# A change to a kernel

A Trainium2 kernel in Tile. Each change is traced through the code before it is run; then its result is given, and at the end why.

## The inputs

From the reference program:

~~~python
D_MODEL = 1024
BATCH = 1
SEQ = 1024
DEPTH = 1
DEC_BATCH = 1
DEC_SEQ = 64
PAST_LEN = 256
CHUNK = 64
Q_BLOCK = 128
HEAD_DIM = 64
FOX_HEADS = 4
DIFF_HEADS = 4
DIFF_DK = 32
DIFF_DV = 64
SB_HEADS = 4
GDN_HEADS = 4
GDN_DK = 64
GDN_DV = 64
CONV_WIDTH = 4
GDN_CHUNK = CHUNK
N_BRANCH = 4
BRANCH_W = 256
D_FF = -(-(8 * D_MODEL) // (3 * 256)) * 256
EPS = 1e-6
GDN_CONV_CH = GDN_HEADS * (2 * GDN_DK + GDN_DV)
FOX_COLS = 3 * FOX_HEADS * HEAD_DIM + FOX_HEADS
DIFF_COLS = 2 * DIFF_HEADS * 2 * DIFF_DK + DIFF_HEADS * DIFF_DV
SB_COLS = 3 * SB_HEADS * HEAD_DIM
GDN_COLS = GDN_CONV_CH + 2 * GDN_HEADS + GDN_HEADS * GDN_DV
GATE_COLS = N_BRANCH * D_MODEL
N_IN = FOX_COLS + DIFF_COLS + SB_COLS + GDN_COLS + GATE_COLS
SPLITS = (FOX_COLS, FOX_COLS + DIFF_COLS, FOX_COLS + DIFF_COLS + SB_COLS, FOX_COLS + DIFF_COLS + SB_COLS + GDN_COLS)
F32 = jnp.float32
kernel_name = 'hybrid_streaming_encoder_step'
_first_inputs = setup_inputs
_narrow_inputs = setup_inputs
~~~

The reference program's inputs, by name, type and shape:

~~~text
x_prompt: float32 [1, 1024, 1024]
x_sample: float32 [1, 64, 1024]
cache_fox_k: float32 [1, 1, 256, 4, 64]
cache_fox_v: float32 [1, 1, 256, 4, 64]
cache_fox_logf: float32 [1, 1, 256, 4]
cache_diff_k: float32 [1, 1, 256, 4, 64]
cache_diff_v: float32 [1, 1, 256, 4, 64]
cache_sb_k: float32 [1, 1, 256, 4, 64]
cache_sb_v: float32 [1, 1, 256, 4, 64]
state_gdn: float32 [1, 1, 4, 64, 64]
state_gdn_conv: float32 [1, 1, 3, 768]
norm1_g: float32 [1, 1024]
w_in: float32 [1, 1024, 7436]
b_fox_f: float32 [1, 4]
diff_lq1: float32 [1, 32]
diff_lk1: float32 [1, 32]
diff_lq2: float32 [1, 32]
diff_lk2: float32 [1, 32]
diff_subln_g: float32 [1, 64]
gdn_conv_w: float32 [1, 4, 768]
gdn_a_log: float32 [1, 4]
gdn_dt_bias: float32 [1, 4]
gdn_norm_g: float32 [1, 64]
w_branch: float32 [1, 4, 256, 1024]
w_out: float32 [1, 1024, 1024]
norm2_g: float32 [1, 1024]
w_ffn_gate: float32 [1, 1024, 2816]
w_ffn_up: float32 [1, 1024, 2816]
w_ffn_down: float32 [1, 2816, 1024]
final_norm_g: float32 [1024]
~~~

## The kernel

This version passes the check below. Parts that the changes do not touch are left out, as marked.

~~~python
import math
from contextlib import ExitStack
import concourse.bass as bass
import concourse.tile as tile
from concourse import mybir
from concourse.masks import make_identity
from concourse._compat import with_exitstack
F16 = mybir.dt.float16
BF16 = mybir.dt.bfloat16
F32 = mybir.dt.float32
AF = mybir.ActivationFunctionType
ALU = mybir.AluOpType
AX = mybir.AxisListType
PSUM = bass.MemoryType.PSUM
P = 128
D = 1024
KD = D // P
SEQ, SMP, PAST = 1024, 64, 256
T = SEQ + SMP
NT = 9
NH = 4
BW = 256
DFF = 2816
KF = DFF // P
EPS = 1e-6
OFF_FOX, OFF_DIFF, OFF_SB, OFF_GDN, OFF_GATE = 0, 772, 1540, 2308, 3340
OFF_ABZ = OFF_GDN + 768
PIECES = [(0, 364), (364, 364), (728, 360)]
WS = 32.0
IWS = 1.0 / WS
PS = 1024.0
IPS = 1.0 / PS
BIG = 1e30
LAM_INIT = 0.8 - 0.6 * math.exp(0.0)
HT = T // 2
GROUPS = (2, 4, 4, 4, 4, 4)
HSLOT = 6
PAIRED = (8, 0, 4, 1, 5, 2, 6, 3, 7)
QORD = (7, 6, 5, 4, 3, 2, 8, 1, 0)
FILL_SB, FILL_FOX, FILL_DIFF, FILL_GDN = 0.0143, 0.006, 0.0155, 8
def rows(t):
    return P if t < 8 else SMP
@with_exitstack
def tile_hybrid_encoder(ctx, tc, i, o):
    nc = tc.nc
    act, vec, gps, pe, sync = nc.scalar, nc.vector, nc.gpsimd, nc.tensor, nc.sync
    def acopy(out, in_, scale=1.0):
        return act.activation(out, in_, AF.Copy, scale=scale)
    def stt(out, in0, s, in1, op0, op1):
        return vec.scalar_tensor_tensor(out=out, in0=in0, scalar=s, in1=in1, op0=op0, op1=op1)
    def tt(out, in0, in1, op, eng=None):
        return (eng or vec).tensor_tensor(out=out, in0=in0, in1=in1, op=op)
    def ts(out, in0, s1, s2, op0, op1=None, eng=None):
        if op1 is None:
            return (eng or vec).tensor_scalar(out=out, in0=in0, scalar1=s1, scalar2=None, op0=op0)
        return (eng or vec).tensor_scalar(out=out, in0=in0, scalar1=s1, scalar2=s2, op0=op0, op1=op1)
    def bc(ap, shape):
        return ap.to_broadcast(shape)
    cp = ctx.enter_context(tc.tile_pool(name="const", bufs=1))
    gs_ = ExitStack()
    gs = gs_.enter_context(tc.tile_pool(name="gs", bufs=1, side="right"))
    up = ctx.enter_context(tc.tile_pool(name="u", bufs=1))
    wp = ctx.enter_context(tc.tile_pool(name="w", bufs=2, reuse_waits="tile"))
    pp_ = ExitStack()
    pp = pp_.enter_context(tc.tile_pool(name="ps", bufs=1, space=PSUM))
    def pd(name="pd"):
        return pp.tile([P, 512], F32, tag="d", name=name, bufs=2)
    def psc(name="psc"):
        return pp.tile([P, 512], F32, tag="s", name=name, bufs=3)
    def pso(name="pso"):
        return pp.tile([P, 512], F32, tag="o", name=name, bufs=1)
    def pgd(name="pgd"):
        return pp.tile([P, 512], F32, tag="g", name=name, bufs=2)
    ident = gs.tile([P, P], F32, name="ident")
    make_identity(nc, ident)
    identb = gs.tile([P, P], BF16, name="identb")
    vec.tensor_copy(identb, ident)
    mh = cp.tile([P, 1], F32, name="mh")
    vec.memset(mh, -0.5)
    mhb = gs.tile([P, 64], F32, name="mhb")
    vec.memset(mhb, -0.5)
    def afsel(t, cols, cm, base, op, fill):
        gps.affine_select(out=t, in_=t, compare_op=op, fill=fill, base=base, pattern=cols, channel_multiplier=cm)
    mk_fox = gs.tile([P, P], BF16, name="mk_fox")
    mk_sb = gs.tile([P, P], BF16, name="mk_sb")
    mk_diff = gs.tile([P, P], BF16, name="mk_diff")
# ... lines 87 to 91 left out
    vec.memset(mk_diff[0:64, 64:128], -BIG)
    def load_unit(parts, n, kk=8):
        with tc.high_priority():
            return load_unit_(parts, n, kk, wt("wh"), wt("wl"))
# ... lines 96 to 98 left out
    def wt(tag):
        pool = wp
        if w3:
            nwt[tag] = nwt.get(tag, 0) + 1
            if nwt[tag] % 3 == 0:
                pool = w3[0]
        return pool.tile([P, 8 * BW], F16, tag=tag, name=tag, bufs=2 if pool is wp else 1)
    def load_unit_(parts, n, kk, wh, wl, w32t=None):
        wh, wl = (a.rearrange("p (k c) -> p k c", k=8) for a in (wh, wl))
        for k0 in range(0, kk, 4):
            kn = min(4, kk - k0)
            w32 = w32t() if w32t else wp.tile([P, 4, BW], F32, tag="w32", name="w32", bufs=3)
# ... lines 111 to 121 left out
    def gemm_b(ps, n, xh, xl, tok, wu, N, ks=None):
        wh, wl = wu
        K = wh.shape[1] if ks is None else ks
        for k in range(K):
            a = xh[:, k, tok:tok + n]
            b = xl[:, k, tok:tok + n]
            pe.matmul(ps[:n, :N], lhsT=a, rhs=wh[:, k, :N], start=(k == 0), stop=False)
            pe.matmul(ps[:n, :N], lhsT=a, rhs=wl[:, k, :N], start=False, stop=False)
            pe.matmul(ps[:n, :N], lhsT=b, rhs=wh[:, k, :N], start=False, stop=(k == K - 1))
    def gemm_2(ps, n, xh, xl, tok, wa, wb, N):
        for k in range(KD):
            for x, q in ((xh, 0), (xh, 1), (xl, 0)):
                for h, w in enumerate((wa, wb)):
                    pe.matmul(ps[h * n:h * n + n, :N], lhsT=x[:, k, tok:tok + n], rhs=w[q][:, k, :N],
                              start=(k == 0 and x is xh and q == 0), stop=(k == KD - 1 and x is xl))
    def gemm_a(ps, wu, m0, xh, xl, off, n, K):
        wh, wl = wu
        for k in range(K):
            a = wh[:, k, m0:m0 + P]
            b = wl[:, k, m0:m0 + P]
            pe.matmul(ps[:, :n], lhsT=a, rhs=xh[:, k, off:off + n], start=(k == 0), stop=False)
            pe.matmul(ps[:, :n], lhsT=a, rhs=xl[:, k, off:off + n], start=False, stop=False)
            mm = pe.matmul(ps[:, :n], lhsT=b, rhs=xh[:, k, off:off + n], start=False, stop=(k == K - 1))
        return mm
    def rms_to(pool, xt, n, g_bc, outh, outl, tok):
        u32 = pool.tile([P, D], F32, tag="nu", name="u32", bufs=2)
        ss = pool.tile([P, 1], F32, tag="nss", name="ss", bufs=3)
        act.activation(u32[:n], xt[:n], AF.Square, accum_out=ss[:n])
        rs = pool.tile([P, 1], F32, tag="nrs", name="rs", bufs=3)
# ... lines 151 to 163 left out
    def xrows(t):
        return xp[t * P:(t + 1) * P] if t < 8 else xs
# ... lines 166 to 169 left out
    sp = sp_.enter_context(tc.tile_pool(name="sp", bufs=1, side="right", reuse_waits="tile"))
    pj = pj_.enter_context(tc.tile_pool(name="pj", bufs=1, side="right", reuse_waits="tile"))
    wa = wa_.enter_context(tc.tile_pool(name="wa", bufs=1, side="right", reuse_waits="tile"))
    u1 = up.tile([P, 2, KD, T], F16, tag="u", name="u1")
    uh, ul = u1[:, 0], u1[:, 1]
    with tc.tile_pool(name="n1", bufs=1, reuse_waits="tile") as n1:
        g1 = n1.tile([P, D], F32, name="g1")
        xts = []
        with tc.high_priority():
            for t in range(NT):
                xt = n1.tile([P, D], F32, tag="xt", name="xt", bufs=6)
                early = sync.dma_start(xt[:rows(t)], xrows(t))
                xts.append(xt)
                if t == 0:
                    sync.dma_start(g1, i["norm1_g"][0].partition_broadcast(P))
                    wua = load_unit_([(w_in, 0, OFF_ABZ, 264), (w_in, 0, OFF_FOX + 768, 4)], 268, 8,
                                     *(wa.tile([P, 8 * 268], F16, name="wa" + q) for q in "hl"),
                                     lambda: wa.tile([P, 4, 268], F32, tag="wa32", name="wa32", bufs=2))
# ... lines 188 to 192 left out
    KW = SEQ + PAST + SMP
    kd_ = {b: tc.dram_tile([KW, 1024 if b == "diff" else 512], F16, name="kd_" + b) for b in ("sb", "fox", "diff")}
    vd = {b: tc.dram_tile([KW, 512], F16, name="vd_" + b) for b in ("sb", "fox", "diff")}
    od = {b: tc.dram_tile([2, P, 2, T], F16, name="od_" + b) for b in ("sb", "fox")}
    gtd = {b: tc.dram_tile([D, T], F32, name="gtd_" + b) for b in ("sb", "fox", "diff", "gdn")}
    for b in ("diff", "gdn"):
        od[b] = tc.dram_tile([T, 512], F16, name="od_" + b)
    abf = gs.tile([P, NT, 12], F32, name="abf")
    vec.memset(abf, 0.0)
    gsm = gs.tile([P, 8], F32, name="gsm")
# ... lines 203 to 206 left out
    nega = gs.tile([P, 4], F32, name="nega")
    with tc.issue_after(early.ins):
        sync.dma_start(nega, i["gdn_a_log"][0].partition_broadcast(P))
    gnb = gs.tile([P, 64], F32, name="gnb")
# ... lines 211 to 213 left out
    wu = wua
    for t in range(NT):
        n = rows(t)
        ps = pd()
# ... lines 218 to 220 left out
        vec.tensor_scalar(out=abf[:n, t, 0:8], in0=ps[:n, 0:8], scalar1=IWS, scalar2=None, op0=ALU.mult)
        vec.tensor_scalar(out=abf[:n, t, 8:12], in0=ps[:n, 264:268], scalar1=IWS, scalar2=None, op0=ALU.mult)
        zt = pj.tile([P, BW], F32, tag="ev32", name="zt", bufs=4)
        acopy(zt[:n], ps[:n, 8:264], 0.5 * IWS)
        hp_.__exit__(None, None, None)
        zh = pj.tile([P, BW], F32, tag="ev32", name="zh", bufs=4)
# ... lines 227 to 232 left out
    fa = gs.tile([P, NT, 8], F32, name="fa")
    tt(fa[:, :, 0:4], abf[:, :, 8:12], bc(gsm[:, None, 0:4], [P, NT, 4]), ALU.add)
    tt(fa[:, :, 4:8], abf[:, :, 0:4], bc(gsm[:, None, 4:8], [P, NT, 4]), ALU.add)
    spl = gs.tile([P, NT, 8], F32, name="spl")
# ... lines 237 to 239 left out
    lf = gs.tile([P, NT + 2, 4], F32, name="lf")
    stt(lf[:, 0:NT], fa[:, :, 0:4], 0.0, spl[:, :, 0:4], ALU.min, ALU.subtract)
    gg = gs.tile([P, NT, 4], F32, name="gg")
# ... lines 243 to 245 left out
    beta = gs.tile([P, NT, 4], F32, name="beta")
# ... lines 247 to 254 left out
    cmp_ = cm_.enter_context(tc.tile_pool(name="cm", bufs=1, side="right", reuse_waits="tile"))
    cc_ = cmp_.tile([NH, 2, SEQ + PAST + SMP], F32, name="cc_")
    cT, cS = cc_[:, 0], cc_[:, 1]
    for t0, cols in (((0, 1, 2, 3), 0), ((4, 5, 6, 7), 512), ((9, 10, 8), 1024)):
        ps = psc("pct")
# ... lines 260 to 265 left out
    z4 = cmp_.tile([NH, SEQ], F32, name="z4")
    vec.memset(z4, 0.0)
    vec.tensor_tensor_scan(out=cS[:, 0:SEQ], data0=cT[:, 0:SEQ], data1=z4, initial=0.0, op0=ALU.add, op1=ALU.add)
    vec.tensor_tensor_scan(out=cS[:, SEQ:], data0=cT[:, SEQ:], data1=z4[:, 0:PAST + SMP], initial=0.0,
                           op0=ALU.add, op1=ALU.add)
# ... lines 271 to 275 left out
    def krow(t):
        return t * P if t < 8 else SEQ + PAST
    def put_k(b, src, s, n, row, r0=0):
        r = slice(r0, r0 + n)
        if b == "diff":
            ks = pj.tile([P, 8, 4, 32], F16, tag="ks", name="ks", bufs=4)
# ... lines 282 to 285 left out
        else:
            ks = pj.tile([P, NH, 2, 64], F16, tag="ks", name="ks", bufs=4)
# ... lines 288 to 291 left out
    def put_v(b, src, s, n, row, r0=0):
        r = slice(r0, r0 + n)
        vs = pj.tile([P, NH, 2, 64], F16, tag="vs", name="vs", bufs=4)
        s4 = src.rearrange("p (h e) -> p h e", h=NH)
        acopy(vs[r, :, 0, :], s4, s)
        stt(vs[r, :, 1, :], s4, s, vs[r, :, 0, :], ALU.mult, ALU.subtract)
        sync.dma_start(vd[b][row:row + n], vs[r].rearrange("p h l e -> p (h l e)"))
    def put_q(b, src, n, t):
        s = -IWS if b == "fox" else IWS
        if b == "diff":
            qs = pj.tile([P, 8, 2, 2, 32], F16, tag="qs", name="qs", bufs=5)
# ... lines 303 to 306 left out
        else:
            qs = pj.tile([P, NH, 2, 2, 64], F16, tag="qs", name="qs", bufs=5)
# ... lines 309 to 315 left out
    def proj_bank():
        nproj[0] += 1
        if not wide[0]:
            return pd()
        return (psc if nproj[0] % 2 else pd)()
    def project(b):
        off = br_off[b]
# ... lines 323 to 329 left out
        for which, name in zip((1, 2), br_out[b]):
            wu = load_unit([(w_in, 0, off + which * BW, BW)], BW)
            put = put_k if which == 1 else put_v
            for j in range(2):
                c32 = pj.tile([P, BW], F32, tag="ev32", name="c32", bufs=4)
                sync.dma_start(c32, i["cache_" + name][0, 0, j * P:(j + 1) * P].rearrange("p h e -> p (h e)"))
                put(b, c32, 1.0, P, SEQ + j * P)
            for t in (8, 0, 1, 2, 3, 4, 5, 6, 7):
# ... lines 338 to 346 left out
                with tc.high_priority():
                    if r0:
                        put_q(b, ps[:n, :BW], n, t)
                    e32 = pj.tile([P, BW], F32, tag="ev32", name="e32", bufs=4)
# ... lines 351 to 358 left out
    def qgeom(t):
        if t < 8:
            return P, 0, (t + 1) * P, [(j, P) for j in range(t + 1)]
        return SMP, SEQ, PAST + SMP, [(8, P), (9, P), (10, SMP)]
    def chunks(W):
        return [(c, min(512, W - c)) for c in range(0, W, 512)]
    def p_tiles(W, n):
        nb = (W + P - 1) // P
        st = at.tile([P, 2, 1024], F16, tag="st", name="st", bufs=3)
        sv = st.rearrange("p a b -> p (a b)")[:, :2 * nb * P].rearrange("p (a b) -> p a b", a=2)
        if W % P:
            vec.memset(sv[:n, :, W:], 0.0)
        pt = at.tile([P, 16, P], F16, tag="pt", name="pt", bufs=4)
        def transpose():
            sync.dma_start_transpose(out=pt[:, 0:2 * nb, 0:n], in_=sv[:n].rearrange("p a b -> p (a b)"))
            return lambda hl, j, ks: pt[:ks, hl * nb + j, 0:n]
        return sv, transpose
    def scores(ps, n, w, q0, q1, kk, col, mask, diag):
        two = q1 is not None
        last = mask is None and not two
        pe.matmul(ps[:n, :w], lhsT=q0, rhs=kk[:, col:col + w], start=True, stop=last)
        if mask is not None:
            pe.matmul(ps[:n, diag:diag + n], lhsT=identb[:n, :n], rhs=mask[:n, :n], start=False, stop=not two)
        if two:
            pe.matmul(ps[:n, :w], lhsT=q1, rhs=kk[:, col:col + w], start=False, stop=True)
    def pv_pair(b, pair, t, n, vt, vl, pts):
        ps = pso("pv")
        nb = len(vl)
        for j, (vi, ks) in enumerate(vl):
            for q, (vh, ph) in enumerate(((0, 0), (1, 0), (0, 1))):
                for hp in range(2):
                    pe.matmul(ps[64 * hp:64 * hp + 64, :n], lhsT=vt[:ks, vi, hp, vh, :],
                              rhs=pts[hp](ph, j, ks), start=(j == 0 and q == 0), stop=(j == nb - 1 and q == 2))
        os_ = at.tile([P, 2, P], F16, tag="os", name="os", bufs=2)
        acopy(os_[:, 0, :n], ps[:, :n], IPS)
        stt(os_[:, 1, :n], ps[:, :n], IPS, os_[:, 0, :n], ALU.mult, ALU.subtract)
        gps.dma_start(od[b][pair, :, :, t * P:t * P + n], os_[:, :, :n])
    def load_kv(b, pair):
        nk = 4 if b == "diff" else 2
        kT = []
        for q in range(0, nk, 2):
            k2 = at.tile([P, 2, KW], F16, tag="k", name="kT", bufs=3)
            sync.dma_start_transpose(out=k2, in_=kd_[b][:, (pair * nk + q) * P:(pair * nk + q + 2) * P])
            kT += [k2[:, 0], k2[:, 1]]
        vt = at.tile([P, 11, 2, 2, 64], F16, tag="v", name="vt", bufs=2)
# ... lines 404 to 408 left out
    def load_q(b, pair, t, n):
        qt = at.tile([P, 4, P], F16, tag="qt", name="qt", bufs=3)
        sync.dma_start_transpose(out=qt[:, :, 0:n], in_=qd[b][t * P:t * P + n, pair * 512:(pair + 1) * 512])
        return qt
    dense, side = [], []
    debt = [0.0]
    def drain(gens, last=None):
        while gens if last is None else last in gens:
            for _ in gens[0]:
                pass
            gens.pop(0)
    def fill(us):
        debt[0] += us
        debt[0] = min(debt[0], us + 4.0)
        while dense and debt[0] > 0:
            c = next(dense[0], None)
            if c is None:
                dense.pop(0)
            else:
                debt[0] -= c
        if side and next(side[0], None) is None:
            side.pop(0)
    def attend_sb():
        for pair in range(2):
            kT, vt = load_kv("sb", pair)
            for t in QORD:
# ... lines 435 to 437 left out
                for hp in range(2):
                    z = at.tile([P, 1024], F32, tag="wk", name="z", bufs=6)
                    e = at.tile([P, 1024], F32, tag="wk", name="e", bufs=6)
                    cu = at.tile([P, 1024], F32, tag="wk", name="cu", bufs=6)
# ... lines 442 to 462 left out
    def attend_fox():
        for pair in range(2):
            kT, vt = load_kv("fox", pair)
            ckb = cb.tile([P, 2, KW], F32, tag="ckb", name="ckb", bufs=1)
            for hp in range(2):
                gps.dma_start(ckb[:, hp], ckd[2 * pair + hp].partition_broadcast(P))
            for t in QORD:
                n, kc, W, vl = qgeom(t)
                qt = load_q("fox", pair, t, n)
                pts = []
                for hp in range(2):
                    s = at.tile([P, 1024], F32, tag="wk", name="s", bufs=6)
                    mn = at.tile([P, 4], F32, tag="sm", name="mn", bufs=6)
                    for c, (c0, w) in enumerate(chunks(W)):
                        ps = psc()
                        diag = W - n - c0 if c0 + w == W else None
                        scores(ps, n, w, qt[:, 2 * hp, :n], qt[:, 2 * hp + 1, :n], kT[hp], kc + c0,
                               mk_fox if diag is not None else None, diag)
                        vec.tensor_tensor_reduce(
                            out=s[:n, c0:c0 + w], in0=ps[:n, :w], in1=ckb[:n, hp, kc + c0:kc + c0 + w], scale=0.125,
                            scalar=(3e38 if c == 0 else mn[:n, c - 1:c]), op0=ALU.add, op1=ALU.min,
                            accum_out=mn[:n, c:c + 1])
                    act.activation(s[:n, :W], s[:n, :W], AF.Exp, scale=-1.0, bias=mn[:n, c:c + 1], accum_out=mn[:n, 2:3])
                    vec.reciprocal(mn[:n, 3:4], mn[:n, 2:3])
                    ts(mn[:n, 3:4], mn[:n, 3:4], PS, None, ALU.mult)
                    sv, tr = p_tiles(W, n)
                    acopy(sv[:n, 0, :W], s[:n, :W], mn[:n, 3:4])
                    stt(sv[:n, 1, :W], s[:n, :W], mn[:n, 3:4], sv[:n, 0, :W], ALU.mult, ALU.subtract)
                    pts.append(tr())
                fill(FILL_FOX * W)
                pv_pair("fox", pair, t, n, vt, vl, pts)
    lq = gs.tile([P, 4, 32], F32, name="lq")
# ... lines 495 to 498 left out
    lam = gs.tile([P, 2], F32, name="lam")
    vec.tensor_reduce(out=lam, in_=lq[:, 0:2], op=ALU.add, axis=AX.X)
    act.activation(lam, lam, AF.Exp)
    nlam = gs.tile([P, 1], F32, name="nlam")
    stt(nlam, lam[:, 1:2], -LAM_INIT, lam[:, 0:1], ALU.add, ALU.subtract)
    gsub = gs.tile([P, 64], F32, name="gsub")
# ... lines 505 to 507 left out
    SC = 32.0 ** -0.5
    def diff_out(pair, t, n, nb, vl, vt, hp, pt, o32):
# ... lines 510 to 515 left out
        t32 = at.tile([P, 64], F32, tag="t64", name="t32", bufs=2)
# ... lines 517 to 520 left out
        sq = at.tile([P, 2, 64], F32, tag="o32", name="sq", bufs=3)
        act.activation(sq[:n], o32[:n], AF.Square)
        ss = at.tile([P, 4], F32, tag="sm", name="ssd", bufs=6)
        vec.tensor_reduce(out=ss[:n, 0:2], in_=sq[:n], op=ALU.add, axis=AX.X)
# ... lines 525 to 528 left out
        os_ = at.tile([P, 2, 2, 64], F16, tag="osd", name="osd", bufs=2)
# ... lines 530 to 533 left out
    def attend_diff():
        for pair in range(2):
            kT, vt = load_kv("diff", pair)
            for t in QORD:
                n, kc, W, vl = qgeom(t)
                nb = len(vl)
                o32 = at.tile([P, 2, 64], F32, tag="o32", name="o32", bufs=3)
                qt = load_q("diff", pair, t, n)
                for hp in range(2):
                    sm = at.tile([P, 16], F32, tag="sm16", name="sm16", bufs=4)
                    pr = []
                    ch = chunks(W)
                    for c in range(2):
                        p = at.tile([P, 1024], F32, tag="wk", name="p", bufs=6)
                        pss = []
                        for cc, (c0, w) in enumerate(ch):
                            ps = psc()
                            m = mk_diff if (t < 8 and c0 + w == W) else None
                            scores(ps, n, w, qt[:, 2 * hp + c, :n], None, kT[2 * hp + c], kc + c0, m, W - n - c0)
                            vec.tensor_reduce(out=sm[:n, 2 * c + cc:2 * c + cc + 1], in_=ps[:n, :w], op=ALU.max, axis=AX.X)
                            pss.append(ps)
                        nm = sm[:n, 4 + c:5 + c]
                        if len(ch) == 2:
                            tt(nm, sm[:n, 2 * c:2 * c + 1], sm[:n, 2 * c + 1:2 * c + 2], ALU.max)
                            ts(nm, nm, -SC, None, ALU.mult)
                        else:
                            ts(nm, sm[:n, 2 * c:2 * c + 1], -SC, None, ALU.mult)
                        for cc, (c0, w) in enumerate(ch):
                            act.activation(p[:n, c0:c0 + w], pss[cc][:n, :w], AF.Exp, scale=SC, bias=nm,
                                           accum_out=sm[:n, 6 + 2 * c + cc:7 + 2 * c + cc])
                        if len(ch) == 2:
# ... lines 565 to 582 left out
    XG = 3 + SEQ + 3 + SMP
    def gdn_project(xg):
        for u2 in range(3):
            wu = load_unit([(w_in, 0, OFF_GDN + u2 * BW, BW)], BW)
            for m in range(2):
                for off, n in PIECES:
                    ps = pd()
                    gemm_a(ps, wu, m * P, uh, ul, off, n, KD)
                    np_ = min(n, SEQ - off)
                    with tc.high_priority():
                        acopy(xg[:, 2 * u2 + m, 3 + off:3 + off + np_], ps[:, :np_], IWS)
                        if np_ < n:
                            acopy(xg[:, 2 * u2 + m, XG - SMP:], ps[:, np_:n], IWS)
# ... lines 596 to 601 left out
    eg = gs.tile([P, 2, 36], F32, name="eg")
    last_tanh = [None]
    def gdn_pass1(g1p, xg):
        ubd = g1p.tile([P, P], F32, name="ubd")
# ... lines 606 to 608 left out
        half = g1p.tile([P, 2, P], F32, name="half")
# ... lines 610 to 613 left out
        ps = pgd("pgc")
# ... lines 615 to 617 left out
        gc = g1p.tile([P, 3, 36], F32, name="gc")
        vec.tensor_copy(gc.rearrange("p a b -> p (a b)"), ps[:, 0:108])
        act.activation(eg, gc[:, 1:3], AF.Exp)
        egc = g1p.tile([P, 36], F32, name="egc")
        act.activation(egc, gc[:, 0], AF.Exp)
        ekd = g1p.tile([P, 36], F32, name="ekd")
# ... lines 624 to 627 left out
        fac = g1p.tile([P, NT, 6, NH], F32, name="fac")
# ... lines 629 to 637 left out
        gcs = g1p.tile([36, P], F32, name="gcs")
# ... lines 639 to 641 left out
        dT = g1p.tile([P, 36, 64], F32, name="dT")
        for c in range(2):
            sync.dma_start(dT[64 * c:64 * c + 64], gcd[:, c].partition_broadcast(64))
        mge = g1p.tile([P, 64], F32, name="mge")
# ... lines 646 to 648 left out
        wc = g1p.tile([P, 6, 4], F32, name="wc")
# ... lines 650 to 653 left out
        def scores_of(t, n, gt, rec2):
# ... lines 655 to 663 left out
            a32 = g1p.tile([P, NH, 64], F32, tag="a32", name="a32", bufs=1)
            n32 = g1p.tile([P, NH, 64], F32, tag="n32", name="n32", bufs=2)
# ... lines 666 to 674 left out
        for grp in range(2):
            lo = 512 * grp
            width = 512 if grp == 0 else 512 + 3 + SMP
            sT = g1p.tile([P, 6, 579], F32, tag="sT", name="sT", bufs=1)
            for j in range(6):
# ... lines 680 to 687 left out
                th = g1p.tile([P, 579], F32, tag="th", name="th", bufs=1)
# ... lines 689 to 696 left out
            for t in (range(0, 4) if grp == 0 else range(4, 9)):
# ... lines 698 to 703 left out
                nat = g1p.tile([P, 8, 64], F32, tag="nat", name="nat", bufs=2)
                acopy(nat[:n].rearrange("p a e -> p (a e)"), pa[:n])
                sq = g1p.tile([P, 8, 64], F32, tag="sqg", name="sqg", bufs=1)
                act.activation(sq[:n].rearrange("p a e -> p (a e)"), pa[:n], AF.Square)
                rr = g1p.tile([P, 8], F32, tag="rr", name="rr", bufs=2)
# ... lines 709 to 711 left out
                ff = g1p.tile([P, 6, NH], F32, tag="ff", name="ff", bufs=2)
                tt(ff[:n, 0:2], fac[:n, t, 0:2], bc(rr[:n, None, 0:4], [n, 2, NH]), ALU.mult, eng=gps)
                tt(ff[:n, 2:6], fac[:n, t, 2:6], bc(rr[:n, None, 4:8], [n, 4, NH]), ALU.mult, eng=gps)
                tv = g1p.tile([P, 6, NH, 64], F32, tag="tv", name="tv", bufs=1)
# ... lines 716 to 718 left out
                stg = g1p.tile([P, 5, NH, 2, 64], F16, tag="stg", name="stg", bufs=1)
# ... lines 720 to 726 left out
                gt = g1p.tile([P, 4, NH, P], F16, tag="gt", name="gt", bufs=2)
                sync.dma_start_transpose(out=gt.rearrange("p v h t -> p (v h) t")[:, :, 0:n],
                                         in_=stg[:n, 1:5].rearrange("p v h l e -> p (v h l e)"))
                rec1 = g1p.tile([P, 1536], F16, tag="rec1", name="rec1", bufs=1)
                rec2 = g1p.tile([P, 1536], F16, tag="rec2", name="rec2", bufs=2)
# ... lines 732 to 736 left out
                vb = g1p.tile([P, NH, 64], F32, tag="vb", name="vb", bufs=1)
# ... lines 738 to 748 left out
    def gdn_solve():
        NP = 17 * NH
        with tc.tile_pool(name="gp2", bufs=1, side="right", reuse_waits="tile") as g2p:
            X = g2p.tile([NP, 2, 32, 32], F32, name="X")
            tmp = g2p.tile([NP, 512], F32, name="tmpx")
# ... lines 754 to 772 left out
    def new_state(S32, Sh, Sl):
        acopy(Sh, S32, 16.0)
        stt(Sl, S32, 16.0, Sh, ALU.mult, ALU.subtract)
    def gdn_seq(g3):
        ttbd = []
        for q in range(2):
            a = g3.tile([P, 2, NH, P], F16, name=f"ttbd{q}")
# ... lines 780 to 782 left out
        for q in range(2):
            a = g3.tile([P, NH, 64], F32, name=f"tt32{q}")
# ... lines 785 to 788 left out
        for q in range(2):
            a = g3.tile([P, 2, NH, 64], F16, name=f"vh{q}")
            vec.memset(a, 0.0)
            vhs.append(a)
        def fresh_state():
            return (g3.tile([P, NH, 64], F16, tag="Sh", name="Sh", bufs=2),
                    g3.tile([P, NH, 64], F16, tag="Sl", name="Sl", bufs=2))
        S32p = g3.tile([P, NH, 64], F32, name="S32p")
        S32s = g3.tile([P, NH, 64], F32, name="S32s")
# ... lines 798 to 800 left out
        for t in [8] + list(range(8)):
# ... lines 802 to 808 left out
            t11 = g3.tile([P, NH, 32], F32, tag="t11", name="t11", bufs=2)
            y21 = g3.tile([P, NH, 32], F32, tag="y21", name="y21", bufs=2)
# ... lines 811 to 833 left out
            rec1 = g3.tile([P, 1536], F16, tag="rec1", name="rec1b", bufs=1)
            rec2 = g3.tile([P, 1536], F16, tag="rec2", name="rec2b", bufs=2)
# ... lines 836 to 839 left out
            qe = g3.tile([P, NH, P], F16, tag="qe", name="qe", bufs=2)
# ... lines 841 to 853 left out
            u0 = g3.tile([P, NH, 64], F32, tag="u0", name="u0", bufs=2)
            acopy(u0[:n].rearrange("p h e -> p (h e)"), pu[:n, 0:256], 16.0)
            kc = g3.tile([P, NH, P], F16, tag="kc", name="kc", bufs=2)
# ... lines 857 to 859 left out
            zt = g3.tile([P, BW], F32, tag="zt", name="ztg", bufs=2)
# ... lines 861 to 863 left out
            for c in range(nch):
# ... lines 865 to 870 left out
                S1 = g3.tile([P, NH, 64], F32, tag="S1", name="S1", bufs=2)
                tt(S1, S32, bc(e4[:, :, None], [P, NH, 64]), ALU.mult)
                vn = g3.tile([P, NH, 64], F32, tag="vn", name="vn", bufs=2)
# ... lines 874 to 898 left out
            sq = g3.tile([P, NH, 64], F32, tag="sqo", name="sqo", bufs=1)
            pov = po[:n, 0:256].rearrange("p (h e) -> p h e", h=NH)
            act.activation(sq[:n], pov, AF.Square)
            ss = g3.tile([P, NH], F32, tag="sso", name="sso", bufs=2)
            vec.tensor_reduce(out=ss[:n], in_=sq[:n], op=ALU.add, axis=AX.X)
            ts(ss[:n], ss[:n], 2.0 ** -18 / 64, EPS, ALU.mult, ALU.add, eng=gps)
            tt(ss[:n], ss[:n], mhb[:n, 0:NH], ALU.pow, eng=gps)
            tt(z4g[:n], z4g[:n], bc(ss[:n, :, None], [n, NH, 64]), ALU.mult)
            tt(z4g[:n], z4g[:n], pov, ALU.mult)
            os_ = g3.tile([P, 2, BW], F16, tag="osg", name="osg", bufs=2)
            acopy(os_[:n, 0], zt[:n])
            tt(os_[:n, 1], zt[:n], os_[:n, 0], ALU.subtract)
            gps.dma_start(od["gdn"][t * P:t * P + n], os_[:n].rearrange("p l c -> p (l c)"))
    bidx = {"fox": 0, "diff": 1, "sb": 2, "gdn": 3}
    def spill_gates(b, sp):
        j = bidx[b]
        for d2 in range(4):
            wu = load_unit([(w_in, 0, OFF_GATE + j * D + d2 * BW, BW)], BW)
            for m in range(2):
                d = 2 * d2 + m
                for off, n in PIECES:
                    pg = pd("pgs")
                    gemm_a(pg, wu, m * P, uh, ul, off, n, KD)
                    th = sp.tile([P, 364], F32, tag="ths", name="ths", bufs=2)
                    with tc.high_priority():
                        acopy(th[:, :n], pg[:, :n], 0.5 * IWS)
                    gps.dma_start(gtd[b][d * P:(d + 1) * P, off:off + n], th[:, :n])
                    yield 3.7
    with tc.tile_pool(name="gp1", bufs=1, side="right", reuse_waits="tile") as g1p:
        xg = g1p.tile([P, 6, XG], F32, name="xg")
        vec.memset(xg[:, :, 0:3], 0.0)
        with tc.issue_after(early.ins):
            for j in range(6):
                sync.dma_start(xg[:, j, 3 + SEQ:6 + SEQ], i["state_gdn_conv"][0, 0][:, j * P:(j + 1) * P].rearrange("w p -> p w"))
# ... lines 933 to 941 left out
    at = ap_.enter_context(tc.tile_pool(name="at", bufs=1, reuse_waits="tile"))
# ... lines 943 to 945 left out
    with tc.issue_after(pre.ins):
        side.append(gdn_solve())
        attend_sb()
    drain(dense)
    drain(side)
    pj_.close()
    cb_ = ExitStack()
    cb = cb_.enter_context(tc.tile_pool(name="cb", bufs=1, side="right", reuse_waits="tile"))
    gd_ = ExitStack()
    g3 = gd_.enter_context(tc.tile_pool(name="gp3", bufs=1, side="right", reuse_waits="tile"))
    dense += [spill_gates(b, sp) for b in gtd]
    side.append(gdn_seq(g3))
    attend_fox()
    drain(side)
    gd_.close()
    cb_.close()
    br_ = ExitStack()
    brp = br_.enter_context(tc.tile_pool(name="br", bufs=1, side="right", reuse_waits="tile"))
    attend_diff()
    drain(dense)
    ap_.close()
    gp_ = ExitStack()
    mT = up.tile([P, 2, KD, T], F16, tag="u", name="mT")
    w3p = ctx.enter_context(tc.tile_pool(name="w3", bufs=1, reuse_waits="tile"))
    w3.append(w3p)
    w_out = i["w_out"][0]
    wus = []
    def load_out(c):
        if len(wus) < 3:
            slots = [wt("wh"), wt("wl")]
        else:
            slots = [w3p.tile([P, 8 * BW], F16, name="wo" + q) for q in "hl"]
        wus.append((c, load_unit_([(w_out, 0, c * BW, BW)], BW, 8, *slots)))
    gt_pool = gp_.enter_context(tc.tile_pool(name="gates", bufs=1, reuse_waits="tile"))
    wbr = i["w_branch"][0]
    pbk = (psc, pgd, psc, pgd, psc)
    nb_ = [0]
    mg = [(brp if d < 3 else gt_pool).tile([P, T], F32, tag=f"mg{d}", name=f"mg{d}") for d in range(KD)]
    order = ("sb", "fox", "diff", "gdn")
    for bi, b in enumerate(order):
        j = bidx[b]
        oT = brp.tile([P, 2, 2, T], F16, tag="oT", name="oT", bufs=2)
        if b in ("sb", "fox"):
            for pr in range(2):
                gps.dma_start(oT[:, :, pr], od[b][pr])
        else:
            sync.dma_start_transpose(out=oT.rearrange("p l r t -> p (l r) t"), in_=od[b])
        wbh = brp.tile([P, 2, D], F16, tag="wbh", name="wbh", bufs=2)
        wbl = brp.tile([P, 2, D], F16, tag="wbl", name="wbl", bufs=2)
        for k in range(2):
            w32 = wp.tile([P, 4, BW], F32, tag="w32", name="wb32", bufs=3)
            wv = w32.rearrange("p a b -> p (a b)")[:, :D]
            sync.dma_start(wv, wbr[j, k * P:(k + 1) * P])
            acopy(wbh[:, k], wv, WS)
            stt(wbl[:, k], wv, WS, wbh[:, k], ALU.mult, ALU.subtract)
        last = bi == len(order) - 1
        for c in {1: (1, 2), 2: (3, 0)}.get(bi, ()):
            load_out(c)
        for d, (off, n) in [(d, PIECES[p]) for p in (0, 2, 1) for d in range(KD)] if last else \
                [(d, p) for d in range(KD) for p in PIECES]:
            th = (brp if bi == 0 else gt_pool).tile([P, 364], F32, tag=("th0" if bi == 0 else "th"), name="thg",
                                                    bufs=(4 if bi == 0 else 12))
            sync.dma_start(th[:, :n], gtd[b][d * P:(d + 1) * P, off:off + n])
            act.activation(th[:, :n], th[:, :n], AF.Tanh)
            pt = pbk[nb_[0] % len(pbk)]("ptb")
            nb_[0] += 1
            last_ptb = gemm_a(pt, (wbh, wbl), d * P, oT[:, 0], oT[:, 1], off, n, 2)
            if bi == 0:
                stt(mg[d][:, off:off + n], th[:, :n], 1.0, pt[:, :n], ALU.add, ALU.mult)
            else:
                stt(th[:, :n], th[:, :n], 1.0, pt[:, :n], ALU.add, ALU.mult)
                tt(mg[d][:, off:off + n], mg[d][:, off:off + n], th[:, :n], ALU.add,
                   eng=vec if (d % 3 == 2 if last else off >= 728) else gps)
            if last:
                sl = slice(off, off + n)
                acopy(mT[:, 0, d, sl], mg[d][:, sl], 0.5 * IWS)
                stt(mT[:, 1, d, sl], mg[d][:, sl], 0.5 * IWS, mT[:, 0, d, sl], ALU.mult, ALU.subtract)
    gp_.close()
    br_.close()
    sp_.close()
    gs_.close()
    xp_ = ctx.enter_context(tc.tile_pool(name="X", bufs=1, reuse_waits="tile"))
    X = xp_.tile([P, 2, 28, HT], F16, name="X")
    op_ = ExitStack()
    opool = op_.enter_context(tc.tile_pool(name="op", bufs=1, reuse_waits="tile"))
    x2p = ctx.enter_context(tc.tile_pool(name="x2", bufs=1, side="right", reuse_waits="tile"))
    Sp = ctx.enter_context(tc.tile_pool(name="S", bufs=1, side="right", reuse_waits="tile"))
    x2a = x2p.tile([P, NT, D], F32, name="x2a")
    x2 = [x2a[:, t] for t in range(NT)]
    g2 = opool.tile([P, D], F32, tag="g2", name="g2")
# ... lines 1036 to 1039 left out
    HK = D // 2
    def norm_into(xt, n, u32, junk):
        ss = opool.tile([P, 1], F32, tag="nss", name="ss", bufs=3)
        act.activation(junk[:n], xt[:n], AF.Square, accum_out=ss[:n])
        rs = opool.tile([P, 1], F32, tag="nrs", name="rs", bufs=3)
        ts(rs[:n], ss[:n], 1.0 / D, EPS, ALU.mult, ALU.add, eng=gps)
        tt(rs[:n], rs[:n], mh[:n], ALU.pow, eng=gps)
        stt(u32[:n], xt[:n], rs[:n], g2[:n], ALU.mult, ALU.mult)
    xlo = [None]
    def norm_pair(xa, xb, n, col, last=False):
        ua = opool.tile([P, 2, HK], F32, tag="nu", name="ua", bufs=2)
        ub = opool.tile([P, 2, HK], F32, tag="nu", name="ub", bufs=2)
        T3_ = opool.tile([P, 3, HK], F32, tag="nT", name="nT", bufs=1)
# ... lines 1053 to 1063 left out
        for src, b0, nb in ((ua, 0, 2), (ub, 2, 2), (T3_, 4, 3)):
            if last and b0 == 2:
                yield
            sh = opool.tile([P, 3, HK], F16, tag="nst", name="nsh", bufs=4)
            sl = opool.tile([P, 3, HK], F16, tag="nst", name="nsl", bufs=4)
            acopy(sh[:n, :nb], src[:n])
            xlo[0] = tt(sl[:n, :nb], src[:n], sh[:n, :nb], ALU.subtract)
            for hl, st in ((0, sh), (1, sl)):
                sync.dma_start_transpose(out=X[:, hl, 4 * b0:4 * (b0 + nb), col:col + n],
                                         in_=st[:n, :nb].rearrange("p a b -> p (a b)"))
    pob = (pd, pgd, pd, pgd)
    def out_tile(t, c, wu):
        n = rows(t)
        ps = pob[nb_[0] % len(pob)]("pout")
        nb_[0] += 1
        with tc.issue_after(last_ptb.ins):
            gemm_b(ps, n, mT[:, 0], mT[:, 1], t * P, wu, BW)
        cs = slice(c * BW, (c + 1) * BW)
        stt(x2[t][:n, cs], ps[:n, :BW], IWS, x2[t][:n, cs], ALU.mult, ALU.add)
    def out_pair(t):
        if 4 <= t < 8:
            return norm_pair(x2[t - 4], x2[t], P, (t - 4) * P, t == PAIRED[-1])
        return norm_pair(x2[8], None, 32, 4 * P) if t == 8 else iter(())
    def out_sample():
        for (ca, wa_), (cb2, wb_) in (wus[0:2], wus[2:4]):
            ps = pob[nb_[0] % len(pob)]("pout")
            nb_[0] += 1
            with tc.issue_after(last_ptb.ins):
                gemm_2(ps, SMP, mT[:, 0], mT[:, 1], 8 * P, wa_, wb_, BW)
            for r, c in ((slice(0, SMP), ca), (slice(SMP, P), cb2)):
                cs = slice(c * BW, (c + 1) * BW)
                stt(x2[8][r, cs], ps[r, :BW], IWS, x2[8][r, cs], ALU.mult, ALU.add)
        up_ = opool.tile([P, 2, HK], F32, tag="nu", name="xup", bufs=2).rearrange("p a b -> p (a b)")
# ... lines 1097 to 1109 left out
    HS = 0.125
    FPC = ((0, 256, ((0, 256),)), (256, 288, ((0, 256), (256, 32))))
    with tc.tile_pool(name="ps2", bufs=1, space=PSUM) as pf:
        hbig = up.tile([P, HSLOT, 2, T], F16, tag="u", name="hT")
        def bank(tag):
            return pf.tile([P, 512], F32, tag=tag, name="p" + tag, bufs=2)
        def w32t(k, c):
            a = wp.tile([P, 4, BW], F32, tag="w32", name="w32f", bufs=3)
            return a.rearrange("p a b -> p (a b)")[:, :k * c].rearrange("p (k c) -> p k c", k=k)
        def ffn_weights(f):
            with tc.high_priority():
# ... lines 1121 to 1124 left out
                if f == 1:
                    wait_x = tc.issue_after(xlo[0].ins)
                    wait_x.__enter__()
                S = Sp.tile([P, 2, 4, P], F32, tag="S", name="S", bufs=1)
# ... lines 1129 to 1131 left out
                def split(h, l, src):
                    acopy(h, src, WS)
                    stt(l, src, WS, h, ALU.mult, ALU.subtract)
# ... lines 1135 to 1148 left out
        XB = {"B11": 0, "B21": 1, "T3": 2, "B22": 3, "T1": 4, "T2": 5, "T4": 6}
        def prod(ps, w, xb, c0, n, start, after=None):
            wh, wl = w
            b0 = 4 * XB[xb]
            with tc.issue_after(after) if after is not None else ExitStack():
                for k in range(4):
                    xh_, xl_ = X[:, 0, b0 + k, c0:c0 + n], X[:, 1, b0 + k, c0:c0 + n]
                    pe.matmul(ps[:, :n], lhsT=wh[:, k], rhs=xh_, start=(start and k == 0), stop=False, skip_group_check=not start)
                    pe.matmul(ps[:, :n], lhsT=wh[:, k], rhs=xl_, start=False, stop=False, skip_group_check=not start)
                    mm = pe.matmul(ps[:, :n], lhsT=wl[:, k], rhs=xh_, start=False, stop=(k == 3), skip_group_check=not start)
            return mm
        ft = None
        def ffn_block(f, piece_major=False):
# ... lines 1162 to 1165 left out
            def tmp(tag):
                if ft is not None:
                    return ft.tile([P, 288], F32, tag=tag, name=tag, bufs=2)
                if tag == "p1":
                    t0.append(opool.tile([P, 3, 256], F32, tag="nst", name="t0", bufs=4))
                return t0[0][:, ("p1", "U2", "p5").index(tag)]
            def tmp2(tag):
                if ft is not None:
                    return ft.tile([P, 2, 288], F32, tag=tag, name=tag, bufs=2)
                if tag == "s2":
                    t0.append(opool.tile([P, 2, 2, 256], F32, tag="g2", name="t2", bufs=1))
                return t0[1][:, ("s2", "c2").index(tag)]
# ... lines 1178 to 1228 left out
            if piece_major:
# ... lines 1230 to 1236 left out
                ft = ctx.enter_context(tc.tile_pool(name="ft", bufs=1, side="right", reuse_waits="tile"))
# ... lines 1238 to 1244 left out
        def down(f0, hts):
            K = len(hts)
# ... lines 1247 to 1267 left out
        fp = ctx.enter_context(tc.tile_pool(name="ff", bufs=1, reuse_waits="tile"))
        acc = {}
        gf = fp.tile([P, D], F32, name="gf")
# ... lines 1271 to 1281 left out
        xo = fp.tile([SMP, D], F32, name="xo")
        sync.dma_start(xo, x2[8][SMP:])
        tt(x2[8][:SMP], x2[8][:SMP], xo, ALU.add)
        for t in (8, 0, 1, 2, 3, 4, 5, 6, 7):
            n = rows(t)
            ss = fp.tile([P, 2], F32, tag="fss", name="fss", bufs=4)
            xh = [x2[t][:n, c * HK:(c + 1) * HK] for c in range(2)]
            dst = o["y_prompt"][0, t * P:(t + 1) * P] if t < 8 else o["y_sample"][0]
            for c in range(2):
                sq = fp.tile([P, HK], BF16, tag="fsq", name="fsq", bufs=2)
# ... lines 1292 to 1302 left out
_INS = ["x_prompt", "x_sample", "cache_fox_k", "cache_fox_v", "cache_fox_logf", "cache_diff_k", "cache_diff_v",
# ... lines 1304 to 1306 left out
def _state(pre, n):
    kv = (1, 1, n, 4, 64)
    return [(pre + "fox_k", kv), (pre + "fox_v", kv), (pre + "fox_logf", (1, 1, n, 4)), (pre + "diff_k", kv),
            (pre + "diff_v", kv), (pre + "sb_k", kv), (pre + "sb_v", kv), (pre + "gdn_state", (1, 1, 4, 64, 64)),
            (pre + "gdn_conv", (1, 1, 3, 768))]
_OUTS = [("y_prompt", (1, 1024, 1024)), ("y_sample", (1, 64, 1024))] + _state("p_", 1024) + _state("s_", 64)
def kernel(**inputs):
# ... lines 1314 to 1319 left out
    arrays, ins, outs = {}, {}, {}
    for name in _INS:
        a = _np.ascontiguousarray(inputs[name])
        arrays[f"in_{name}_dram"] = a
        ins[name] = nc.dram_tensor(f"in_{name}_dram", a.shape, _mybir.dt.from_np(a.dtype), kind="ExternalInput").ap()
    for name, shape in _OUTS:
        outs[name] = nc.dram_tensor(f"out_{name}_dram", shape, _mybir.dt.float32, kind="ExternalOutput").ap()
# ... lines 1327 to 1331 left out
~~~

## The check

Each version is built for the chip and then run in the instruction-level simulator with its race detector on. The run must end, and the outputs must be finite and agree with the reference within bounds. A version can fail by a data race, a semaphore race, a deadlock, NaN or inf, wrong values, a read of memory that it has not written, or a refusal by the build. The simulator fills memory that was never written with NaN and refuses most reads of bytes that still belong to an earlier tile. Tile gives a tile its slot at its first write; tiles of one tag take their slots in the order in which the code first writes them, while other ready work may be reordered; a deadlock over slots is found when the kernel is built. The race detector takes semaphore waits and drains, with what follows from them, as order. Queue order serves between TensorE's matmuls and transposes, except in the row-tile case below; on another engine it does not order a compute instruction's write after an earlier compute instruction's read, whatever the distance. It also counts as data races, when nothing orders them, two engines on one PSUM bank and 32-partition quadrant, reads included; two matmuls from different row tiles of one tiling mode into one bank and quadrant; and two Pool instructions in which different Q7 cores both read or both write the same 16 partitions, the cores being counted from each operand's start partition. A wait on an engine's compute instruction covers its earlier compute instructions. Most reads of SBUF or PSUM bytes last written under another tensor's name are refused, padding included.

## Change 1, to the kernel above

~~~diff
--- before.py
+++ after.py
@@ -376,11 +376,12 @@
     def scores(ps, n, w, q0, q1, kk, col, mask, diag):
         two = q1 is not None
         last = mask is None and not two
-        pe.matmul(ps[:n, :w], lhsT=q0, rhs=kk[:, col:col + w], start=True, stop=last)
+        mm = pe.matmul(ps[:n, :w], lhsT=q0, rhs=kk[:, col:col + w], start=True, stop=last)
         if mask is not None:
             pe.matmul(ps[:n, diag:diag + n], lhsT=identb[:n, :n], rhs=mask[:n, :n], start=False, stop=not two)
         if two:
             pe.matmul(ps[:n, :w], lhsT=q1, rhs=kk[:, col:col + w], start=False, stop=True)
+        return mm
     def pv_pair(b, pair, t, n, vt, vl, pts):
         ps = pso("pv")
         nb = len(vl)
@@ -549,7 +550,9 @@
                         for cc, (c0, w) in enumerate(ch):
                             ps = psc()
                             m = mk_diff if (t < 8 and c0 + w == W) else None
-                            scores(ps, n, w, qt[:, 2 * hp + c, :n], None, kT[2 * hp + c], kc + c0, m, W - n - c0)
+                            mm = scores(ps, n, w, qt[:, 2 * hp + c, :n], None, kT[2 * hp + c], kc + c0, m, W - n - c0)
+                            if pair == 1 and t == 3:
+                                gate_mark[0] = mm
                             vec.tensor_reduce(out=sm[:n, 2 * c + cc:2 * c + cc + 1], in_=ps[:n, :w], op=ALU.max, axis=AX.X)
                             pss.append(ps)
                         nm = sm[:n, 4 + c:5 + c]
@@ -910,6 +913,7 @@
             tt(os_[:n, 1], zt[:n], os_[:n, 0], ALU.subtract)
             gps.dma_start(od["gdn"][t * P:t * P + n], os_[:n].rearrange("p l c -> p (l c)"))
     bidx = {"fox": 0, "diff": 1, "sb": 2, "gdn": 3}
+    gate_mark = [None]
     def spill_gates(b, sp):
         j = bidx[b]
         for d2 in range(4):
@@ -918,7 +922,8 @@
                 d = 2 * d2 + m
                 for off, n in PIECES:
                     pg = pd("pgs")
-                    gemm_a(pg, wu, m * P, uh, ul, off, n, KD)
+                    with tc.issue_after(gate_mark[0].ins) if b == "gdn" else ExitStack():
+                        gemm_a(pg, wu, m * P, uh, ul, off, n, KD)
                     th = sp.tile([P, 364], F32, tag="ths", name="ths", bufs=2)
                     with tc.high_priority():
                         acopy(th[:, :n], pg[:, :n], 0.5 * IWS)
@@ -953,7 +958,7 @@
     cb = cb_.enter_context(tc.tile_pool(name="cb", bufs=1, side="right", reuse_waits="tile"))
     gd_ = ExitStack()
     g3 = gd_.enter_context(tc.tile_pool(name="gp3", bufs=1, side="right", reuse_waits="tile"))
-    dense += [spill_gates(b, sp) for b in gtd]
+    dense += [spill_gates(b, sp) for b in ("sb", "fox", "diff")]
     side.append(gdn_seq(g3))
     attend_fox()
     drain(side)
@@ -965,7 +970,6 @@
     drain(dense)
     ap_.close()
     gp_ = ExitStack()
-    mT = up.tile([P, 2, KD, T], F16, tag="u", name="mT")
     w3p = ctx.enter_context(tc.tile_pool(name="w3", bufs=1, reuse_waits="tile"))
     w3.append(w3p)
     w_out = i["w_out"][0]
@@ -982,8 +986,14 @@
     nb_ = [0]
     mg = [(brp if d < 3 else gt_pool).tile([P, T], F32, tag=f"mg{d}", name=f"mg{d}") for d in range(KD)]
     order = ("sb", "fox", "diff", "gdn")
+    late = spill_gates("gdn", sp)
+    ptb = []
     for bi, b in enumerate(order):
         j = bidx[b]
+        if bi == len(order) - 1:
+            for _ in late:
+                pass
+            mT = up.tile([P, 2, KD, T], F16, tag="u", name="mT")
         oT = brp.tile([P, 2, 2, T], F16, tag="oT", name="oT", bufs=2)
         if b in ("sb", "fox"):
             for pr in range(2):
@@ -999,7 +1009,7 @@
             acopy(wbh[:, k], wv, WS)
             stt(wbl[:, k], wv, WS, wbh[:, k], ALU.mult, ALU.subtract)
         last = bi == len(order) - 1
-        for c in {1: (1, 2), 2: (3, 0)}.get(bi, ()):
+        for c in {2: (1, 2), 3: (3, 0)}.get(bi, ()):
             load_out(c)
         for d, (off, n) in [(d, PIECES[p]) for p in (0, 2, 1) for d in range(KD)] if last else \
                 [(d, p) for d in range(KD) for p in PIECES]:
@@ -1009,13 +1019,15 @@
             act.activation(th[:, :n], th[:, :n], AF.Tanh)
             pt = pbk[nb_[0] % len(pbk)]("ptb")
             nb_[0] += 1
-            last_ptb = gemm_a(pt, (wbh, wbl), d * P, oT[:, 0], oT[:, 1], off, n, 2)
+            ptb.append(gemm_a(pt, (wbh, wbl), d * P, oT[:, 0], oT[:, 1], off, n, 2))
+            if len(ptb) % 3 == 0 and not last:
+                next(late, None)
             if bi == 0:
                 stt(mg[d][:, off:off + n], th[:, :n], 1.0, pt[:, :n], ALU.add, ALU.mult)
             else:
                 stt(th[:, :n], th[:, :n], 1.0, pt[:, :n], ALU.add, ALU.mult)
                 tt(mg[d][:, off:off + n], mg[d][:, off:off + n], th[:, :n], ALU.add,
-                   eng=vec if (d % 3 == 2 if last else off >= 728) else gps)
+                   eng=gps if last and d % 3 != 2 else vec)
             if last:
                 sl = slice(off, off + n)
                 acopy(mT[:, 0, d, sl], mg[d][:, sl], 0.5 * IWS)
@@ -1076,7 +1088,7 @@
         n = rows(t)
         ps = pob[nb_[0] % len(pob)]("pout")
         nb_[0] += 1
-        with tc.issue_after(last_ptb.ins):
+        with tc.issue_after(ptb[-9 if t == 0 else -1].ins):
             gemm_b(ps, n, mT[:, 0], mT[:, 1], t * P, wu, BW)
         cs = slice(c * BW, (c + 1) * BW)
         stt(x2[t][:n, cs], ps[:n, :BW], IWS, x2[t][:n, cs], ALU.mult, ALU.add)
@@ -1088,7 +1100,7 @@
         for (ca, wa_), (cb2, wb_) in (wus[0:2], wus[2:4]):
             ps = pob[nb_[0] % len(pob)]("pout")
             nb_[0] += 1
-            with tc.issue_after(last_ptb.ins):
+            with tc.issue_after(ptb[-9].ins):
                 gemm_2(ps, SMP, mT[:, 0], mT[:, 1], 8 * P, wa_, wb_, BW)
             for r, c in ((slice(0, SMP), ca), (slice(SMP, P), cb2)):
                 cs = slice(c * BW, (c + 1) * BW)
~~~

### Trace

1. The hunks in order.
- `scores` returns its first matmul `mm`. No access changes.
- `attend_diff` stores `mm` in `gate_mark[0]` when `pair == 1 and t == 3`.
- `gate_mark = [None]` is new, placed before `spill_gates`.
- In `spill_gates`, `gemm_a` into `pgs` (PSUM tag d) sits under `issue_after` for gdn only.
- `dense` loses the gdn generator.
- `mT` (pool `u`, tag u) is created later, at `bi == 3`.
- `late = spill_gates("gdn", sp)` and `ptb = []` are new; `late` is exhausted at `bi == 3`.
- `load_out` moves from `{1: (1, 2), 2: (3, 0)}` to `{2: (1, 2), 3: (3, 0)}`.
- `ptb.append(...)` replaces `last_ptb`, and every third non-last product calls `next(late, None)`.
- The engine choice for the `mg` add changes.
- `out_tile` and `out_sample` wait on `ptb[-9]` or `ptb[-1]`.

2. Could `gate_mark[0]` be None or make a cycle? QORD holds 3 and pair reaches 1, so `attend_diff()` fills it, finally with the last such `mm`. The first `next(late, None)` comes after `attend_diff()`. The marked matmul is earlier in the code, and both instructions are TensorE. The sb, fox and diff generators take the `ExitStack()` arm without touching the mark. No backward edge results.

3. Could `mT` overwrite `u1` while late gates read it? The order at `bi == 3` is `for _ in late: pass`, then `mT = up.tile(...)`. All reads of `uh, ul` are traced by then, and the first `mT` write is the `acopy(mT[:, 0, d, sl], ...)` inside the last branch. Its slot therefore waits on the gate matmuls, which need nothing from `mT`.

4. Trips of `late`. It has 4 units × 2 × 3 = 24 yields. Each of branches 0, 1 and 2 has 24 products, hence 8 `next` calls, 24 in all. Calls 1 to 8 are in bi 0, 9 to 16 in bi 1, and 17 to 24 in bi 2. A unit is loaded on calls 1, 7, 13 and 19. The drain at `bi == 3` only ends the generator. All writes of `gtd["gdn"]` are traced before its reads in the last branch; they are Tile-tracked DRAM tiles, and all 8 × 3 pieces are written.

5. Is the pool of `ths` still open? `sp_.close()` comes after `br_.close()`, so `sp` is alive. Tag ths has 2 buffers of 364 floats, as before. PSUM tag d was already used by `pgs`, while the `ptb` products use s and g, so the gate evacuation does not wait on a branch tile.

6. Weight slots. `load_unit` takes `wt("wh"), wt("wl")`. The printed rule is `if w3: nwt[tag] = nwt.get(tag, 0) + 1`, with `pool = w3[0]` where the count divides by 3, `bufs=2` in `wp` and `bufs=1` in `w3`. `w3.append(w3p)` runs before the branch loop, so the late units are now counted. Earlier units leave the count alone because `w3` is empty; the initial value is in an unseen line, and `.get(tag, 0)` points to an empty dict.

Before the change, with no late units: `load_out(1)` is count 1 in wp, `load_out(2)` is count 2 in wp, `load_out(3)` is count 3 in w3, and `load_out(0)` takes private `wo` tiles. Four units live together fit.

7. The same count after the change:
- call 1, late d2=0: count 1, wp slot A.
- call 7, late d2=1: count 2, wp slot B.
- call 13, late d2=2: count 3, w3.
- start of bi 2, `load_out(1)`: count 4, wp, takes A once late d2=0 is read.
- `load_out(2)`: count 5, wp, takes B.
- call 19, late d2=3: count 6, w3, after late d2=2.
- bi 3, `load_out(3)`: `len(wus)` is 2, so `wt`: count 7, wp.
- `load_out(0)`: `len(wus)` is 3, private `wo`.

Count 7 needs a wp slot of tag wh. Both are held by `wus[0]` (c=1) and `wus[1]` (c=2), not by finished gate units.

8. Can A be released before `wus[2]` is needed? Its readers are the output products. `out_sample` runs `for (ca, wa_), (cb2, wb_) in (wus[0:2], wus[2:4])`: one `gemm_2` with c=1 and 2, then one with c=3 and 0. Each token tile also needs all four column blocks, since `x2[t][:n, cs]` is filled per c. The calling loop is left out. The order is indicated by `PAIRED = (8, 0, 4, ...)` and by the new marks: `out_sample` and `t == 0` wait on `ptb[-9]`, the last product of piece 2, while all others wait on `ptb[-1]`. Sample and tile 0 therefore come first, and the pairing of t-4 with t in `out_pair` asks for whole rows tile by tile.

9. Can the scheduler step around it by running the c=1 products of later tiles first? Their results go to `pob = (pd, pgd, pd, pgd)`, tags d and g with 2 buffers each. Tiles of one tag are first written in code order. The second `gemm_2` of `out_sample` first writes its `pout` tile only when `wus[2]` is loaded. Later `pout` tiles of that tag, which hold c=2 reads for tiles 0 to 7, must follow. So:
- the load of `wus[2]` waits for the release of `wus[0]` or `wus[1]`;
- that release waits for c=1 or c=2 products of the later token tiles;
- those wait for their `pout` turn behind the sample's second product or behind a c=3 product;
- each of those products waits for `wus[2]`.

This closes a circle. Were the loop to take another order, it might open, but step 8's marks and `PAIRED` speak against that.

10. Could `high_priority` or the `w3` slot help? Priority reorders ready work only. Count 7 is bound to `wp` by the line `pool = wp`, and the w3 slot freed by late d2=3 is of another pool. No escape is printed.

11. Remaining places. The `mg` add on `vec` has SBUF operands, `mg[d]` and `th`, both starting at partition 0, which is legal. On `gps` it is the same elementwise SBUF form as before. For `ptb[-9]`: the last branch runs pieces 0, 2, 1 with 8 products each, so -8 to -1 are piece 1 (tokens 364 to 727) and -9 ends piece 2. Tile 0 reads tokens 0 to 127 and the sample 1024 to 1087, both covered; the data dependencies on `mT` are tracked besides. The PSUM tag order between `ptb` in g and `pout` in g stays code order.

12. Weighing. The gate move, the `mT` timing and the marks hold. The weight rotation does not: four extra counted units shift the third output block from `w3` into `wp`, whose two slots hold output blocks that stay in use. The slot deadlock should be found at build, ahead of any simulated value. The remaining doubt is the unprinted calling loop and the initial `nwt`.

Verdict before the run: it deadlocks (chance of passing: 8 in 100).

### Result

The version deadlocked.

~~~text
DeadlockException: Deadlock detected!
Tile wh_14714 (needed by I-14718, InstActivation from kernel.py::48) is waiting for a slot of tag 'wh' (without tag= or offset=, a tile's tag is its name) of pool 'w' (bufs=2); all of that tag's slots are held by wh_14159, wh_14169.
Tile w32f_16218 (needed by I-16220, InstDMACopy from kernel.py::1136) is waiting for a slot of tag 'w32' of pool 'w' (bufs=3); all of that tag's slots are held by w32_14716, w32_14720, w32f_16217.
If the tiles on a line above must be live at the same time, raise bufs= for their tag or give some of them another tag.
  line 1339, in kernel: with _tile.TileContext(nc, schedule_with_timeline_sim=True) as tc:
~~~

## Trying a fix

Steps 7 to 9 found it: wh_14714 is count 7, `load_out(3)`, refused while wh_14159 and wh_14169, blocks 1 and 2, hold both slots of `w`. Its w32_14716 and w32_14720, with w32f_16217, then block w32f_16218. The third block needs the `w3` slot.

~~~diff
--- before.py
+++ after.py
@@ -976,6 +976,8 @@
     wus = []
     def load_out(c):
-        if len(wus) < 3:
+        if len(wus) < 2:
             slots = [wt("wh"), wt("wl")]
+        elif len(wus) == 2:
+            slots = [w3p.tile([P, 8 * BW], F16, tag=q, name=q, bufs=1) for q in ("wh", "wl")]
         else:
             slots = [w3p.tile([P, 8 * BW], F16, name="wo" + q) for q in "hl"]
~~~

Block 3 takes the `w3` slot behind the last gate unit, whose readers are all traced before `load_out(3)` and need no output block. Blocks 1 and 2 keep `w`, block 0 keeps `wo`, so all four can live together. No space is added. The count stays at 6, so later `wt` calls keep the parent's phase modulo 3. A second fault behind the build's stop, in the late gates or the earlier output products, is the remaining risk. Chance of passing: 84 in 100.

The patched version passed the check.

The run confirms that the build completes and the check passes with block 3 in `w3`; the patched version was not run on a chip. The patch cures the fault and keeps the whole change. Block 3 now queues behind the last gate unit in `w3`. Count 7 assumes that the left-out start of `nwt` is empty. The phase of later `wt` calls rests on left-out lines too, and no second fault showed.

## Why change 1 failed

The deciding rule is in the code: `wt` picks the pool from a running count of requests, not from what is live, and it counts only once `w3` is filled. Before the change the output blocks were the first requests counted after that, at 1, 2 and 3, so the third fell to `w3` and the three had a slot each. Gate units used the same helper earlier, uncounted.

On a chip. The build stops while the instructions are being ordered, so no program exists and nothing reaches a chip.

The trace in hindsight. Steps 6 and 7 decided it: the count in `wt` and the eight-entry list, which recounts correctly, with call 19 at product 57 inside `bi == 2` (products 49 to 72). Steps 8 and 9 rested on a left-out calling loop, inferred from `PAIRED` and the marks. Step 6 rested on an unseen start value of `nwt`. The message settles that a `wh` tile finds both `w` slots held, which fits a start at 0. The exact order of the output loop remains likely only. The patched version keeps the later `mT`, the gate mark, the `ptb[-9]` marks and the engine choice, and it passed.

To carry over. When a change adds or moves requests through a helper that rotates pools by a running count, list every request in code order with its count and pool. Then check that the tiles that must be live together, at any point, still fit the slots of each pool.
